# A change to a kernel

A Trainium2 kernel in Tile. Each change is traced through the code before it is run; then its result is given, and at the end why.

## The inputs

From the reference program:

~~~python
D_MODEL = 1024
BATCH = 1
SEQ = 512
DEPTH = 2
DEC_BATCH = 8
DEC_SEQ = 4
PAST_LEN = 4096
PAGE_SIZE = 128
N_A_LAYERS = DEPTH // 2
N_B_LAYERS = DEPTH - N_A_LAYERS
POOL_WINDOWS = (2, 4, 8, 16)
N_POOL_GROUPS = len(POOL_WINDOWS)
POOL_WIDTH = D_MODEL
POOL_GROUP = POOL_WIDTH // N_POOL_GROUPS
POOL_BUF = max(POOL_WINDOWS) - 1
MLA_HEADS = 8
QK_NOPE = 128
QK_ROPE = 64
V_HEAD = 128
KV_RANK = 256
Q_RANK = 384
MLA_WIDTH = MLA_HEADS * V_HEAD
MLA_SCALE = (QK_NOPE + QK_ROPE) ** -0.5
ROPE_THETA = 10000.0
Q_BLOCK = 128
MEM_TOKENS = 256
MEM_HEADS = 4
MEM_HEAD_DIM = 128
MEM_WIDTH = MEM_HEADS * MEM_HEAD_DIM
MEM_SCALE = MEM_HEAD_DIM ** -0.5
IN_A = 2 * POOL_WIDTH + 2 * MEM_WIDTH
IN_B = Q_RANK + MLA_WIDTH + 2 * MEM_WIDTH
OUT_W = POOL_WIDTH + MEM_WIDTH
EPS = 1e-6
kernel_name = 'yoco_pool_mla_memory_decoder'
~~~

The reference program's inputs, by name, type and shape:

~~~text
x_prompt: float32 [1, 512, 1024]
x_sample: float32 [8, 4, 1024]
state_pool: float32 [1, 8, 15, 1024]
cache_ckv: float32 [320, 128, 256]
cache_krope: float32 [320, 128, 64]
cache_mem_k: float32 [2, 8, 256, 4, 128]
cache_mem_v: float32 [2, 8, 256, 4, 128]
page_table: int32 [8, 32]
mem_prompt: float32 [1, 256, 1024]
g_norm: float32 [2, 1024]
w_in_a: float32 [1, 1024, 3072]
w_pool_grp: float32 [1, 4, 256, 256]
pool_scale: float32 [1, 1024]
w_in_b: float32 [1, 1024, 2432]
g_q_latent: float32 [1, 384]
w_q_up: float32 [1, 384, 1536]
g_kv_in: float32 [1024]
w_kv_down: float32 [1024, 320]
g_kv_latent: float32 [256]
w_k_up: float32 [256, 8, 128]
w_v_up: float32 [256, 8, 128]
g_mem: float32 [2, 1024]
w_mem_k: float32 [2, 1024, 512]
w_mem_v: float32 [2, 1024, 512]
w_out: float32 [2, 1536, 1024]
g_final: float32 [1024]
~~~

## The kernel

This version passes the check below. Parts that the changes do not touch are left out, as marked.

~~~python
from contextlib import ExitStack
import concourse.bass as bass
import concourse.tile as tile
from concourse import mybir
from concourse._compat import with_exitstack
F32 = mybir.dt.float32
F32R = mybir.dt.float32r
U32 = mybir.dt.uint32
I32 = mybir.dt.int32
AF = mybir.ActivationFunctionType
ALU = mybir.AluOpType
AX = mybir.AxisListType
P = 128
D = 1024
KD = 8
SEQ = 512
NB = 8
NT = 4
NS = NB * NT
N = SEQ + NS
HALF = N // 2
EPS = 1e-6
MEM_SCALE = 128 ** -0.5
MLA_SCALE = 192 ** -0.5
PAD = 15
ULEN = PAD + SEQ + NB * (PAD + NT)
SOFF = PAD + SEQ
C_ID, C_MASK, C_JSUM, C_SEL = 0, 128, 256, 384
C_NCOS, C_NSIN, C_IFIX, C_MOD, C_TMASK, C_ALL = 416, 448, 480, 544, 546, 550
@with_exitstack
def trunk_kernel(ctx: ExitStack, tc: tile.TileContext, A, O):
    nc = tc.nc
    PSUM = bass.MemoryType.PSUM
    count = [0]
    def nm(s):
        count[0] += 1
        return f"{s}{count[0]}"
    class Pool:
        def __init__(self, name, side, **tags):
            self.cm = tc.tile_pool(name=nm(name), bufs=1, side=side, reuse_waits="tile")
            self.p = self.cm.__enter__()
            self.tags = tags
        def __call__(self, tag, dt=F32, n=None):
            size, bufs = self.tags[tag]
            t = self.p.tile([P, size], dt, tag=tag, name=nm(tag), bufs=bufs)
            return t if n is None else t[:, :n]
        def close(self):
            self.cm.__exit__(None, None, None)
    class Banks:
        def __init__(self, **tags):
            self.cm = tc.tile_pool(name=nm("ps"), bufs=1, space=PSUM, reuse_waits="tile")
            self.p = self.cm.__enter__()
            self.tags = tags
        def __call__(self, tag):
            return self.p.tile([P, 512], F32, tag=tag, name=nm(tag), bufs=self.tags[tag])
        def close(self):
            self.cm.__exit__(None, None, None)
    def fr(ap):
        return ap.bitcast(F32)
    turn = [0]
    def evac(out, src):
        turn[0] += 1
        if turn[0] % 5:
            nc.scalar.copy(out, src)
        else:
            nc.vector.tensor_copy(out, src)
    def split(h, l, src, eng=None):
        nc.scalar.copy(h, src)
        (eng or nc.vector).tensor_tensor(out=l, in0=src, in1=fr(h), op=ALU.subtract)
        return h, l
    def mm3(out, wh, wl, xh, xl, start, stop):
        nc.tensor.matmul(out, lhsT=wh, rhs=xh, start=start, stop=False)
        nc.tensor.matmul(out, lhsT=wh, rhs=xl, start=False, stop=False)
        nc.tensor.matmul(out, lhsT=wl, rhs=xh, start=False, stop=stop)
    def mm3_late(out, wh, wl, xh, xl, start, stop):
        nc.tensor.matmul(out, lhsT=wh, rhs=xh, start=start, stop=False)
        nc.tensor.matmul(out, lhsT=wl, rhs=xh, start=False, stop=False)
        nc.tensor.matmul(out, lhsT=wh, rhs=xl, start=False, stop=stop)
    const_cm = tc.tile_pool(name="const", bufs=1, side="left")
# ... lines 80 to 87 left out
    def cst(shape, dt=F32):
        return const.tile(shape, dt, name=nm("c"))
    def st(n):
        return small("s", n=n)
    cp = cst([P, C_ALL])
# ... lines 93 to 103 left out
    def transpose(out, in_, k=P):
        nc.tensor.transpose(out, in_, ident[:k, :k])
    G_N, G_KV, G_M, G_PS, G_CKV, G_Q, NG = 0, 16, 24, 40, 48, 50, 53
# ... lines 107 to 115 left out
    def gain(base, k):
        return gT[:, base + k : base + k + 1]
    def rstd_cols(ssq, n, rows, width, r=None):
        v = st(n)
        nc.vector.tensor_scalar(
            out=v[:rows], in0=ssq[:rows], scalar1=1.0 / width, scalar2=EPS, op0=ALU.mult, op1=ALU.add
        )
        r = st(n) if r is None else r
        nc.gpsimd.tensor_tensor(out=r[:rows], in0=v[:rows], in1=mhalf[:rows, :n], op=ALU.pow)
        return r
    def spread(r, bc):
        ps = ps_("tr")
        for j in range(4):
            transpose(ps[:, j * P : (j + 1) * P], r[:, j : j + 1].broadcast_to([P, P]))
        nc.vector.tensor_copy(bc[:, :SEQ], ps)
        ps = ps_("tr")
        transpose(ps[:, :NS], r[:NS, 4:5].broadcast_to([NS, P]), NS)
        nc.vector.tensor_copy(bc[:, SEQ:], ps[:, :NS])
        return bc
# ... lines 135 to 143 left out
        ps = ps_("tr")
# ... lines 145 to 152 left out
    def normed(base, also={}, do=None):
        out = []
        for k in range(KD):
            if k in also:
                do(*also[k])
            h, l = ph("h", F32R), ph("h", F32R)
            nc.scalar.activation(h, xT[k], AF.Copy, scale=gain(base, k))
            nc.vector.scalar_tensor_tensor(
                out=l, in0=xT[k], scalar=gain(base, k), in1=fr(h), op0=ALU.mult, op1=ALU.subtract
            )
            out.append((h, l))
        return out
    def load_w(src, k, c):
        t = pw("wr")
        v = t[:, : k * c].rearrange("p (k c) -> p k c", k=k)
        nc.sync.dma_start(v, src)
        return t, v
    def split_w(t, k, c, eng=None):
        n = k * c
        h, l = split(pw("wh", F32R, n), pw("wl", F32R, n), t[:, :n], eng)
        return h.rearrange("p (k c) -> p k c", k=k), l.rearrange("p (k c) -> p k c", k=k)
    def products(ps, half, wh, wl, c, xs, ks):
        o = half * HALF
        n = len(ks)
        for i, k in enumerate(ks):
            h, l = xs[k]
            mm3(
                ps, wh[:, i, c], wl[:, i, c], h[:, o : o + HALF], l[:, o : o + HALF], i == 0, i == n - 1
            )
    def proj(wh, wl, c0, cn, xs, ks, done):
        for half in range(2):
            ps = ps_("pa")
            products(ps[:cn, :HALF], half, wh, wl, slice(c0, c0 + cn), xs, ks)
            done(half, ps)
    def unit(w, xs, f, z, part, eng=None):
        t, v = load_w(w[f], KD, P)
        wh, wl = split_w(t, KD, P, eng or nc.gpsimd)
        proj(wh, wl, 0, P, xs, range(KD), lambda half, ps: part(z, half, ps))
        return z
    def scaled(out, half, ps, bc, scale=None):
# ... lines 193 to 219 left out
    def gate_unit(w, xs, f, z, eng=None):
        return unit(w, xs, f, z, gate_part, eng)
    memr = cst([P, 2])
    def mem_project(l, kvp):
# ... lines 224 to 291 left out
        return res
    def mem_scores(ma, h, qh, ql, kv):
        kh, kl = kv[:2]
        es = []
# ... lines 296 to 311 left out
    def mem_values(ma, h, es, kv, gate):
        vh, vl = kv[2:]
        po = ps_("pa")
        for m in range(2):
            ps = ps_("tr")
            for i in range(4):
                transpose(ps[:, i * P : (i + 1) * P], es[i // 2][:, i % 2, m * P : (m + 1) * P])
            th, tl = ma("p", F32R), ma("p", F32R)
            split(th, tl, ps)
            c = slice(h * P, (h + 1) * P)
            mm3_late(po, vh[:, m, c], vl[:, m, c], th, tl, m == 0, m == 1)
        nc.vector.tensor_tensor(out=gate[:, :SEQ], in0=po, in1=gate[:, :SEQ], op=ALU.mult)
    def spread_view(z):
        return z.rearrange("p (h b c) -> p h b c", h=4, c=36)[:, :, :, :NT]
# ... lines 326 to 338 left out
        nx, sm, rs = st(1), st(1), st(1)
# ... lines 340 to 345 left out
        ps = ps_("tr")
# ... lines 347 to 380 left out
        ps = ps_("tr")
# ... lines 382 to 433 left out
    def first_w(i, part):
        c = slice(part * 512, part * 512 + 512)
        split(fw[i][0][:, c], fw[i][1][:, c], first[i][:, c])
# ... lines 437 to 455 left out
    wh, wl = split_w(t, KD, P)
# ... lines 457 to 464 left out
    def gate_a(f):
        gt[f] = gate_unit(wa, hx, 8 + f, pg("g"))
# ... lines 467 to 471 left out
    def mix(k, pool):
        mixed[k] = split(pool("h", F32R), pg("g", F32R), gm[k - 8] if k >= 8 else gt[k])
# ... lines 474 to 534 left out
            def done(half, ps):
                o = half * HALF
                nc.vector.scalar_tensor_tensor(
                    out=gt[f][:, o : o + HALF],
                    in0=ps[:, :HALF],
                    scalar=gain(G_PS, f),
                    in1=gt[f][:, o : o + HALF],
                    op0=ALU.mult,
                    op1=ALU.mult,
                )
# ... lines 545 to 606 left out
        ps = ps_("pa")
# ... lines 608 to 625 left out
    dram = ctx.enter_context(tc.tile_pool(name="dram", bufs=1, space=bass.MemoryType.DRAM))
    x1d = dram.tile([4, P, D], F32, name="x1d")
# ... lines 628 to 637 left out
    ps = ps_("tr")
# ... lines 639 to 655 left out
    def rope_T(x, rows, n, tab, tmp):
        cosT, sinT = tab
        sw, y = tmp(), tmp()
        for r in range(0, rows, 64):
            nc.scalar.copy(sw[r : r + 32, :n], x[r + 32 : r + 64, :n])
            nc.vector.tensor_copy(sw[r + 32 : r + 64, :n], x[r : r + 32, :n])
        nc.vector.tensor_tensor(out=sw[:rows, :n], in0=sw[:rows, :n], in1=sinT[:rows, :n], op=ALU.mult)
        nc.vector.tensor_tensor(out=y[:rows, :n], in0=x[:rows, :n], in1=cosT[:rows, :n], op=ALU.mult)
        nc.vector.tensor_tensor(out=y[:rows, :n], in0=y[:rows, :n], in1=sw[:rows, :n], op=ALU.add)
        return y
# ... lines 666 to 669 left out
    kr = rope_T(kr0, 64, N, tab, lambda: rp("y"))
    ck_nat = cst([NS, 256])
    for f in range(2):
        nc.gpsimd.dma_start(O["ckv_T"][f], ck[f])
    nc.gpsimd.dma_start(O["kr_T"], kr[:64])
    ps = ps_("tr")
    for f in range(2):
        transpose(ps[:NS, f * P : (f + 1) * P], ck[f][:, SEQ:])
    nc.vector.tensor_copy(ck_nat, ps[:NS, :256])
    ckT_s = cst([P, 2, NS])
    krT_s = cst([64, NS])
    for f in range(2):
        nc.vector.tensor_copy(ckT_s[:, f, :], ck[f][:, SEQ:])
    nc.vector.tensor_copy(krT_s, kr[:64, SEQ:])
    ckx = [split(pc("c", F32R), pc("c", F32R), ck[f][:, :SEQ]) for f in range(2)]
    kkh, kkl = pc("c", F32R), pc("c", F32R)
    for r in (0, 64):
        nc.scalar.copy(kkh[r : r + 64, :SEQ], kr[:64, :SEQ])
    for r in (0, 64):
        nc.vector.tensor_tensor(out=kkl[r : r + 64, :SEQ], in0=kr[:64, :SEQ], in1=fr(kkh)[:64, :SEQ], op=ALU.subtract)
    rp.close()
    wb = A["w_in_b"]
    cq = []
    for f in range(3):
        cq.append(unit(wb, hx, f, cr("c"), lambda z, half, ps: scaled(z, half, ps, rstd)))
    rq = rstd_from_T(cq, 384, pc("r"))
    cqs = cst([P, 3, NS])
    cqx = []
    for k in range(3):
        nc.vector.tensor_scalar_mul(cq[k], cq[k], gain(G_Q, k))
        nc.vector.tensor_copy(cqs[:, k, :], cq[k][:, SEQ:])
        cqx.append(split(pc("c", F32R), pc("c", F32R), cq[k][:, :SEQ]))
    cr.close()
    pg = Pool("pg", "right", g=(N, 9))
    pm = Pool("pm", "right", g=(N, 4))
    QT = cst([P, 2, NB, NS])
    Qr = cst([P, NB, 2, NS])
    nc.gpsimd.memset(Qr, 0.0)
    idx = cst([P, 160], U32)
    listed = cst([P, 160], I32)
    nc.sync.dma_start(listed[:, :32], A["page_rows"].unsqueeze(1).broadcast_to([8, 16, 32]))
    nc.sync.dma_start(listed[:, 32:], A["page_pairs"].unsqueeze(1).broadcast_to([2, 64, 128]))
    for c, size, n in ((slice(0, 32), 16.0, 0), (slice(32, 160), 64.0, 1)):
        nc.vector.tensor_scalar(
            out=idx[:, c],
            in0=listed[:, c],
            scalar1=size,
            scalar2=cp[:, C_MOD + n : C_MOD + n + 1],
            op0=ALU.mult,
            op1=ALU.add,
        )
    def sample_q():
        sq = Pool("sq", "left", a=(512, 4), w=(2048, 1), wq=(1536, 2))
        ps = ps_("ac")
        for k in range(3):
            t = sq("wq")
            nc.sync.dma_start(t.rearrange("p (f c) -> p f c", f=12), A["w_q"][:, :, k, :])
            for j in range(4):
                nc.tensor.matmul(
                    ps[j * NS : (j + 1) * NS, :384],
                    lhsT=cqs[:, k, :],
# ... lines 731 to 735 left out
        nc.vector.tensor_copy(
            rq4[:, :P].rearrange("p (j t) -> p j t", j=4), rq[:, SEQ:].unsqueeze(1).broadcast_to([P, 4, NS])
        )
        pc_ = ps_("tr")
# ... lines 740 to 748 left out
        t2 = r[:, 192:256].rearrange("p (h c) -> p h c", h=2)
        rv = r[:, :128].rearrange("p (h c) -> p h c", h=2)
        cb = ncos.unsqueeze(1).broadcast_to([P, 2, 32])
        sb = nsin.unsqueeze(1).broadcast_to([P, 2, 32])
        nc.vector.tensor_tensor(out=t1, in0=x1, in1=cb, op=ALU.mult)
        nc.vector.tensor_tensor(out=t2, in0=x2, in1=sb, op=ALU.mult)
# ... lines 755 to 758 left out
        ps = ps_("tr")
        for hh in range(2):
# ... lines 761 to 764 left out
        for par in range(2):
# ... lines 766 to 784 left out
        ps = ps_("ac")
        for hh in range(2):
            for j in range(4):
# ... lines 788 to 793 left out
                )
        ql = sq("a")
        nc.vector.tensor_copy(ql, ps)
        ps = ps_("tr")
        for i in range(4):
            transpose(ps[:, i * P : (i + 1) * P], ql[:, i * P : (i + 1) * P])
        for hh in range(2):
            for k in range(2):
                c = (hh * 2 + k) * P
                nc.vector.tensor_copy(
                    QT[:, k].rearrange("p b (j h t) -> p j b h t", j=4, h=2)[:, :, :, hh, :],
                    ps[:, c : c + P].rearrange("p (j b t) -> p j b t", j=4, b=NB),
                )
        sq.close()
    sample_q()
    gt = [None] * 8
    gs = cst([P, 12, NS])
    def gate_b(f):
        gt[f] = gate_unit(wb, hx, 3 + f, pg("g"))
        nc.vector.tensor_copy(gs[:, f, :], gt[f][:, SEQ:])
    gm = [gate_unit(wb, hx, 15 + i, pm("g")) for i in range(2)]
    def mem_between(i):
        if i < 2:
            gm.append(gate_unit(wb, hx, 17 + i, pm("g")))
        else:
            gate_b(i - 2)
    mem_branch(wb, hx, 11, 1, gm, mem_between)
    gmd = dram.tile([4, P, SEQ], F32, name="gmd")
    for h in range(4):
        nc.gpsimd.tensor_copy(gs[:, 8 + h, :], gm[h][:, SEQ:])
        nc.gpsimd.dma_start(gmd[h], gm[h][:, :SEQ])
    pm.close()
    ps_.close()
    pe_order = tc.manual_schedule(engines={mybir.EngineType.PE})
    pe_order.__enter__()
    class Thread:
        def __init__(self, gen, base, span, work, at=0.0):
            self.gen, self.base, self.span, self.work = gen, base, span, work
            self.spent, self.at, self.until, self.done = 0.0, at, None, False
        def behind(self):
            return self.base + self.span * self.spent / self.work
    now = [0.0]
    def weave(threads, last):
        while not all(t.done for t in last):
            can = [
                t
                for t in threads
                if not t.done and t.at <= now[0] and (t.until is None or t.until())
            ]
            if not can:
                now[0] += 0.1
                assert now[0] < 2000
                continue
            t = min(can, key=Thread.behind)
            t.until = None
            got = next(t.gen, None)
            if got is None:
                t.done = True
            elif callable(got):
                t.until = got
            else:
                now[0] += got[0]
                t.spent += got[0]
                t.at = now[0] + got[1]
    rb = Banks(tr=2, ac=2)
    hb = Banks(pa=1, po=1, hs=2)
    def ps_(tag):
        return (rb if tag in rb.tags else hb)(tag)
    pro = Pool("pro", "right", kr=(D, 2), kt=(512, 6), rt=(512, 3), os=(2048, 1))
    nats = Pool("nats", "right", nat=(2048, 4))
    ckv_rows = A["cache_ckv"].rearrange("n (r s) c -> (n r) (s c)", s=8)
    stats_m = cst([P, NB])
    stats_s = cst([P, NB])
    ostore = pro("os").rearrange("p (b c) -> p b c", b=NB)
    rounds = [(b, r) for b in range(NB) for r in range(2)]
    loaded, scored = {}, {}
    def load_round(n):
        b, r = rounds[n]
        nat, kr = [], pro("kr")
        for hr in range(2):
            col = b * 4 + r * 2 + hr
            t = nats("nat")
            off = bass.IndirectOffsetOnAxis(ap=idx[:, col : col + 1], axis=0)
            tc.keep_in_program_order(
                nc.gpsimd.indirect_dma_start(out=t, out_offset=None, in_=ckv_rows, in_offset=off)
            )
            nat.append(t.rearrange("p (s c) -> p s c", s=8))
        for g in range(8):
            c = 32 + (b * 2 + r) * 8 + g
            off = bass.IndirectOffsetOnAxis(ap=idx[:, c : c + 1], axis=0)
            tc.keep_in_program_order(
                nc.gpsimd.indirect_dma_start(
                    out=kr[:, g * P : (g + 1) * P], out_offset=None, in_=A["krope_T"], in_offset=off
                )
            )
        loaded[n] = nat, kr.rearrange("p (g q i r) -> p q i g r", g=8, q=4, i=2), now[0] + 10.0
    even = [0]
    def kt_evac(out, src):
        even[0] += 1
        if even[0] % 3:
            nc.scalar.copy(out, src)
        else:
            nc.vector.tensor_copy(out, src)
    def round_scores():
        for n, (b, r) in enumerate(rounds):
            yield lambda: n in loaded and loaded[n][2] <= now[0]
            nat, krt = loaded[n][:2]
            kt = {}
            def turn_keys(ih, k, hr):
                ps = ps_("tr")
                for par in range(2):
                    for i in range(2):
                        c = (par * 2 + i) * P
                        transpose(ps[:, c : c + P], nat[hr][:, 4 * ih + 2 * i + par, k * P : (k + 1) * P])
                x = pro("kt")
                kt_evac(x, ps)
                kt[ih, hr, k] = x
                return 0.44, 0.5
            ss = None
            for ih in range(2):
                for k in range(2):
                    for hr in range(2):
                        if (ih, hr, k) not in kt:
                            yield turn_keys(ih, k, hr)
                if ih == 0:
                    yield turn_keys(1, 0, 0)
                else:
                    yield 0.0, 0.8
                ss = ss or ps_("ac")
                o = ss[:, ih * 256 : (ih + 1) * 256]
                for k in range(2):
                    for j in range(4):
                        nc.tensor.matmul(
                            o[j * NS : (j + 1) * NS, :],
                            lhsT=QT[:, k, b, :],
                            rhs=kt[ih, j % 2, k][:, j // 2 * 256 : (j // 2 + 1) * 256],
                            start=k == 0,
                            stop=False,
                        )
                for par in range(2):
                    nc.tensor.matmul(
                        o[64 * par : 64 * par + 64, :].rearrange("p (i g r) -> p i g r", i=2, g=8),
                        lhsT=Qr[:, b].rearrange("p f c -> p (f c)"),
                        rhs=krt[:, 2 * ih + par],
                        start=False,
                        stop=True,
                    )
                yield 1.3, 0.0
            nx, sm = st(1), st(1)
            nc.vector.tensor_reduce(out=nx, in_=ss, axis=AX.X, op=ALU.max, negate=True)
            e = pro("rt")
            nc.scalar.activation(e, ss, AF.Exp, bias=nx, accum_out=sm)
            scored[n] = nat, e, nx, sm, now[0] + 2.5
    def round_values():
        first_part = None
        for n, (b, r) in enumerate(rounds):
            yield lambda: n in scored and scored[n][4] <= now[0]
            nat, e, nx, sm = scored[n][:4]
            ps = ps_("tr")
            for i in range(4):
                transpose(ps[:, i * P : (i + 1) * P], e[:, i * P : (i + 1) * P])
            pT = pro("rt")
            nc.vector.tensor_copy(pT, ps)
            yield 0.44, 1.3
            po = ps_("ac")
            for i in range(4):
                for j in range(4):
                    par, hr = j // 2, j % 2
                    nc.tensor.matmul(
                        po[j * NS : (j + 1) * NS, :256],
                        lhsT=pT[:, i * P + j * NS : i * P + (j + 1) * NS],
                        rhs=nat[hr][:, 2 * i + par, :],
                        start=i == 0,
                        stop=i == 3,
                    )
                if i == 1:
                    yield 0.86, 0.0
            if n + 2 < len(rounds):
                load_round(n + 2)
            if r == 0:
                nc.scalar.copy(ostore[:, b, :], po[:, :256])
                first_part = nx, sm
            else:
                nx0, sm0 = first_part
                mn = stats_m[:, b : b + 1]
                nc.vector.tensor_tensor(out=mn, in0=nx0, in1=nx, op=ALU.min)
                w = st(4)
                nc.vector.tensor_tensor(out=w[:, 0:1], in0=mn, in1=nx0, op=ALU.subtract)
                nc.vector.tensor_tensor(out=w[:, 1:2], in0=mn, in1=nx, op=ALU.subtract)
                nc.scalar.activation(w[:, 2:4], w[:, 0:2], AF.Exp)
                sc = stats_s[:, b : b + 1]
                nc.vector.tensor_tensor(out=sc, in0=sm0, in1=w[:, 2:3], op=ALU.mult)
                nc.vector.scalar_tensor_tensor(out=sc, in0=sm, scalar=w[:, 3:4], in1=sc, op0=ALU.mult, op1=ALU.add)
                nc.vector.tensor_scalar_mul(ostore[:, b, :], ostore[:, b, :], w[:, 2:3])
                nc.vector.scalar_tensor_tensor(
                    out=ostore[:, b, :], in0=po[:, :256], scalar=w[:, 3:4], in1=ostore[:, b, :], op0=ALU.mult, op1=ALU.add
                )
            yield 0.86, 0.0
    def gates_late():
        for f in range(4, 8):
            t, v = load_w(wb[3 + f], KD, P)
            wh, wl = split_w(t, KD, P, nc.vector)
            z = pg("g")
            for half in range(2):
                ps = ps_("po" if half else "pa")
                o = half * HALF
                for k in range(KD):
                    h, l = hx[k]
                    mm3(
                        ps[:, :HALF], wh[:, k, :], wl[:, k, :], h[:, o : o + HALF], l[:, o : o + HALF],
                        k == 0, k == KD - 1,
                    )
                    if k % 2 and k < KD - 1:
                        yield 0.75, 0.0
                gate_part(z, half, ps)
                yield 0.75, 0.0
            gt[f] = z
            nc.vector.tensor_copy(gs[:, f, :], z[:, SEQ:])
    load_round(0)
    load_round(1)
    total = 134.0
    rs = Thread(round_scores(), 0.0, 1.0, 98.0)
    rv = Thread(round_values(), 0.0, 1.0, 34.0)
    gl = Thread(gates_late(), 0.0, 24 / total, 24.0)
    weave([rv, rs, gl], [gl])
    ph.close()
    pw.close()
    pat = Pool(
        "pat", "left", tab=(512, 2), qw=(384, 1), qh=(384, 2), ql=(384, 2), wu=(512, 1), wuh=(512, 2), wul=(512, 2),
        vx=(D, 2), kx=(512, 4), qr=(512, 3), e0=(128, 1), e1=(256, 1), e2=(384, 1), e3=(512, 1), p=(512, 4), q=(512, 5),
    )
    tab = [pat("tab"), pat("tab")]
    nc.sync.dma_start(tab[0], A["c_cos"][:, :SEQ])
    nc.sync.dma_start(tab[1], A["c_sin"][:, :SEQ])
    def pair_weights(src, j):
        t = pat("wu")
        nc.sync.dma_start(
            t.rearrange("p (k c) -> p k c", k=2),
            src[:, 2 * j : 2 * j + 2, :].rearrange("(k p) h c -> p k (h c)", p=P),
        )
        h, l = split(pat("wuh", F32R), pat("wul", F32R), t)
        return h.rearrange("p (k c) -> p k c", k=2), l.rearrange("p (k c) -> p k c", k=2)
    def values(j):
        wh, wl = pair_weights(A["w_v_up"], j)
        vh = pat("vx", F32R).rearrange("p (s c) -> p s c", s=4)
        vl = pat("vx", F32R).rearrange("p (s c) -> p s c", s=4)
        for s0 in range(0, 4, 2):
            ps = ps_("pa").rearrange("p (s c) -> p s c", s=2)
            for s in range(2):
                c = slice((s0 + s) * P, (s0 + s + 1) * P)
                for k in range(2):
                    h, l = ckx[k]
                    mm3(ps[:, s, :], h[:, c], l[:, c], wh[:, k, :], wl[:, k, :], k == 0, k == 1)
                if s == 0:
                    yield 0.7, 0.0
            split(vh[:, s0 : s0 + 2, :], vl[:, s0 : s0 + 2, :], ps)
            yield 0.7, 1.8
        valued_by[j] = vh, vl
    def q_weights(f):
        t = pat("qw")
        nc.sync.dma_start(t, A["w_q"][:, f].rearrange("p k c -> p (k c)"))
        return split(pat("qh", F32R), pat("ql", F32R), t)
    def q_proj(f, out):
        qh, ql = q_weights(f)
        ps = ps_("pa")
        for k in range(3):
            c = slice(k * P, (k + 1) * P)
            mm3(ps, qh[:, c], ql[:, c], cqx[k][0], cqx[k][1], k == 0, k == 2)
            if k < 2:
                yield 0.7, 0.0
        nc.vector.scalar_tensor_tensor(
            out=out, in0=ps, scalar=MLA_SCALE, in1=rq[:, :SEQ], op0=ALU.mult, op1=ALU.mult
        )
        yield 0.7, 1.2
    def head_inputs():
        for h in range(8):
            j, hh = h // 2, h % 2
            if hh == 0:
                yield lambda: heads_scored[0] >= 2 * j - 1
                x = pt("t", n=SEQ)
                yield from q_proj(3 * j + 2, x)
                y = rope_T(x, P, SEQ, tab, lambda: pt("t", n=SEQ))
                rope_of[j] = []
                for half in range(2):
                    a, b = 64 * half, 64 * (1 - half)
                    s = pat("qr", F32R)
                    nc.scalar.copy(s[a : a + 64, :], y[a : a + 64, :])
                    nc.vector.tensor_tensor(
                        out=s[b : b + 64, :], in0=y[a : a + 64, :], in1=fr(s)[a : a + 64, :], op=ALU.subtract
                    )
                    rope_of[j].append(s)
                wk = pair_weights(A["w_k_up"], j)
            yield lambda: heads_scored[0] >= h - 1
            q = pat("q")
            yield from q_proj(3 * j + hh, q)
            qh, ql = split(pat("q", F32R), pat("q", F32R), q)
            c2 = slice(hh * P, (hh + 1) * P)
            ps = ps_("pa")
            for k in range(2):
                mm3(ps, wk[0][:, k, c2], wk[1][:, k, c2], ckx[k][0], ckx[k][1], k == 0, k == 1)
                if k == 0:
                    yield 0.7, 0.0
            kh, kl = split(pat("kx", F32R), pat("kx", F32R), ps)
            inputs_of[h] = qh, ql, kh, kl, now[0] + 3.0
            yield 0.7, 1.8
            if hh == 0:
                yield lambda: heads_valued[0] >= 2 * j
                yield from values(j)
    def heads():
        for h in range(8):
            yield lambda: h in inputs_of and inputs_of[h][4] <= now[0]
            qh, ql, kh, kl = inputs_of[h][:4]
            qr = rope_of[h // 2][h % 2]
            es = []
            for i in range(4):
                n = (i + 1) * P
                c = slice(i * P, n)
                ps = ps_("hs")
                mm3(ps[:, :n], qh[:, c], ql[:, c], kh[:, :n], kl[:, :n], True, False)
                nc.tensor.matmul(ps[:, :n], lhsT=qr[:, c], rhs=kkh[:, :n], start=False, stop=False)
                nc.tensor.matmul(ps[:, :n], lhsT=qr[:, c], rhs=kkl[:, :n], start=False, stop=True)
                nc.vector.tensor_tensor(out=ps[:, c], in0=ps[:, c], in1=cmask, op=ALU.add)
                nx, sm, rs_ = st(1), st(1), st(1)
                nc.vector.tensor_reduce(out=nx, in_=ps[:, :n], axis=AX.X, op=ALU.max, negate=True)
                e = pat(f"e{i}")
                nc.scalar.activation(e, ps[:, :n], AF.Exp, bias=nx, accum_out=sm)
                nc.vector.reciprocal(out=rs_, in_=sm)
                nc.vector.tensor_scalar_mul(e, e, rs_)
                es.append(e)
                yield 0.29 * (i + 1), 1.5 if i in (1, 2) else 0.0
            heads_scored[0] += 1
# ... lines 1125 to 1129 left out
            def turn_weights(j):
                n = (4 - j) * P
                ps = ps_("hs")
                for i in range(j, 4):
                    transpose(ps[:, (i - j) * P : (i - j + 1) * P], es[i][:, j * P : (j + 1) * P])
                th, tl = pat("p", F32R), pat("p", F32R)
                split(th[:, :n], tl[:, :n], ps[:, :n])
                return th, tl
# ... lines 1138 to 1156 left out
    def combine(cb):
        ps = ps_("tr")
# ... lines 1159 to 1180 left out
        L = P + NS
        yield 0.5, 2.0
        ps = ps_("tr")
# ... lines 1184 to 1201 left out
        ps = ps_("tr")
# ... lines 1203 to 1223 left out
        ps = ps_("tr")
# ... lines 1225 to 1245 left out
        on = cb("t")
        nc.vector.tensor_copy(on, po)
        yield 0.5, 2.0
        ps = ps_("tr")
# ... lines 1250 to 1281 left out
        ps = ps_("tr")
# ... lines 1283 to 1294 left out
    def mix_b(k):
        if k >= 8:
            t = fin("m")
            nc.gpsimd.dma_start(t, gmd[k - 8])
            mixed[k] = split(pc("c", F32R), pt("t", F32R, SEQ), t)
        else:
            mixed[k] = split(pc("c", F32R), pg("g", F32R, SEQ), gt[k][:, :SEQ])
# ... lines 1302 to 1306 left out
    def slab(t, fh, s):
        k = order[s][0]
        v = t.rearrange("p (k c) -> p k c", k=2)
        src = wo[k * P : (k + 2) * P, fh * 512 : (fh + 1) * 512]
        nc.sync.dma_start(v, src.rearrange("(k p) c -> p k c", p=P))
        return v
    def prepare(fh, s):
        if fh == 0:
            for k in order[s]:
                mix_b(k)
        t = fin("wr")
        slab(t, fh, s)
        wh, wl = split(fin("wh", F32R), fin("wl", F32R), t, nc.gpsimd)
        return wh.rearrange("p (k c) -> p k c", k=2), wl.rearrange("p (k c) -> p k c", k=2)
# ... lines 1321 to 1334 left out
    def out_rows(fh):
        pts = [ps_("oa") for _ in range(4)]
        def run(s, j, wh, wl):
            c = slice(j * P, (j + 1) * P)
            for i, k in enumerate(order[s]):
                h, l = mixed[k]
                mm3(pts[j], h[:, c], l[:, c], wh[:, i, :], wl[:, i, :], s == 0 and i == 0, s == 5 and i == 1)
        def done(j):
            f = slice(fh * 512, (fh + 1) * 512)
            xf = x1n[j][:, f]
            nc.vector.tensor_tensor(out=xf, in0=pts[j], in1=xf, op=ALU.add)
            nc.scalar.activation(fin("j"), xf, AF.Square, accum_out=ssq[:, 2 * j + fh : 2 * j + fh + 1])
            if fh == 0:
                nc.vector.tensor_tensor(out=xf, in0=xf, in1=gfin[:, f], op=ALU.mult)
                return
            sq = st(1)
            nc.vector.tensor_tensor(
                out=sq, in0=ssq[:, 2 * j : 2 * j + 1], in1=ssq[:, 2 * j + 1 : 2 * j + 2], op=ALU.add
            )
            r = rstd_cols(sq, 1, P, D)
            nc.scalar.activation(x1n[j][:, :512], x1n[j][:, :512], AF.Copy, scale=r)
            nc.sync.dma_start(O["y_p"][0, j * P : (j + 1) * P, :512], x1n[j][:, :512])
            nc.vector.scalar_tensor_tensor(out=xf, in0=xf, scalar=r, in1=gfin[:, f], op0=ALU.mult, op1=ALU.mult)
            nc.sync.dma_start(O["y_p"][0, j * P : (j + 1) * P, 512:], xf)
        late = []
        for s in range(6):
            if slabs:
                prepared.append(prepare(*slabs.pop(0)))
            wh, wl = prepared.pop(0)
            late.append((s, wh, wl))
            if s in (3, 4):
                continue
            for j in range(4):
                for one in late:
                    run(one[0], j, *one[1:])
                    yield 1.4, 0.0
                if s == 5:
                    done(j)
            late = []
    out0 = Thread(out_rows(0), 118 / total, 33 / total, 33.0, now[0] + 8.0)
    weave([rv, rs, out0], [rv, rs, out0])
    nats.close()
    cb = Pool("cb", "right", v=(D, 2), t=(512, 4), c=(96, 3), ws=(D, 2))
    def sample_out():
        yield from combine(cb)
        for fh in range(2):
            psm = ps_("ac")
            for s, ks in enumerate(order):
                v = slab(cb("ws"), fh, s)
                for i, k in enumerate(ks):
                    for j in range(4):
                        nc.tensor.matmul(
                            psm[j * NS : (j + 1) * NS, :P],
                            lhsT=gs[:, k, :],
                            rhs=v[:, i, j * P : (j + 1) * P],
                            start=s == 0 and i == 0,
                            stop=s == 5 and i == 1,
                        )
                yield 0.44, 1.0
            fs = slice(fh * P, (fh + 1) * P)
            nc.vector.tensor_tensor(out=x1s[:, fs], in0=psm[:, :P], in1=x1s[:, fs], op=ALU.add)
            nc.scalar.activation(fin("j")[:, :P], x1s[:, fs], AF.Square, accum_out=sss[:, fh : fh + 1])
        sq = st(1)
        nc.vector.tensor_tensor(out=sq, in0=sss[:, 0:1], in1=sss[:, 1:2], op=ALU.add)
        yield 0.0, 1.5
        po = ps_("tr")
        nc.tensor.matmul(po[:, 0:1], lhsT=jsum, rhs=sq, start=True, stop=True)
        r = rstd_cols(po[:, 0:1], 1, P, D)
        nc.vector.scalar_tensor_tensor(out=x1s, in0=x1s, scalar=r, in1=gfs, op0=ALU.mult, op1=ALU.mult)
        for j in range(4):
            nc.sync.dma_start(
                O["y_s"].rearrange("b t (f j c) -> j (b t) f c", f=2, j=4)[j],
                x1s[j * NS : (j + 1) * NS, :].rearrange("p (f c) -> p f c", f=2),
            )
    so = Thread(sample_out(), -1.0, 1.0, 30.0, now[0])
    out1 = Thread(out_rows(1), 0.0, 1.0, 33.0, now[0])
    weave([so, out1], [so, out1])
    pe_order.__exit__(None, None, None)
    for p in (cb, pro, pg, pc, fin, pt, pr, small):
        p.close()
    const_cm.__exit__(None, None, None)
    hb.close()
    rb.close()
_INS = [
    "cache_ckv", "cache_mem_v", "w_pool_grp", "w_kv_down", "w_k_up", "w_v_up",
    "w_mem_k", "w_mem_v", "g_final",
]
_OUTS = [
    ("y_p", (1, 512, 1024)),
    ("y_s", (8, 4, 1024)),
    ("pool_T", (KD, P, PAD + NB * PAD)),
    ("ckv_T", (2, P, N)),
    ("kr_T", (64, N)),
    ("mem_k", (2, 1, 256, 4, 128)),
    ("mem_v", (2, 1, 256, 4, 128)),
]
def _layouts(a):
    import numpy as np
    c = np.ascontiguousarray
    x = np.concatenate([a["x_prompt"][0], a["x_sample"].reshape(NS, D)], axis=0)
    gains = [a["g_norm"].reshape(-1), a["g_kv_in"], a["g_mem"].reshape(-1), a["pool_scale"][0], a["g_kv_latent"]]
    gains = np.concatenate(gains + [a["g_q_latent"][0]])
    order = [8, 9, 10, 11, 6, 7, 4, 5, 2, 3, 0, 1]
    wo = a["w_out"][0].reshape(12, P, KD, P)[order].reshape(2, 6, P, KD, P)
    wq = a["w_q_up"][0].reshape(3, P, 4, 2, 192)
    nope = wq[..., :128].transpose(2, 3, 1, 0, 4)
    rope = wq[..., 128:].transpose(2, 1, 0, 3, 4).reshape(4, 1, P, 3, P)
    return {
        "x_T": c(x.T.reshape(KD, P, N)),
        "gains": c(gains.reshape(-1, P).T),
        "mem_T": c(a["mem_prompt"][0].T.reshape(KD, P, 256).transpose(1, 0, 2).reshape(P, KD * 256)),
        "state_T": c(
            a["state_pool"][0].reshape(NB * PAD, KD, P).transpose(2, 1, 0).reshape(P, KD * NB * PAD)
        ),
        "mem_kT": c(a["cache_mem_k"].transpose(0, 1, 4, 3, 2)),
        "w_in_a": c(a["w_in_a"][0].reshape(KD, P, -1, P).transpose(2, 1, 0, 3)),
        "w_in_b": c(a["w_in_b"][0].reshape(KD, P, -1, P).transpose(2, 1, 0, 3)),
        "w_out_a": c(wo.transpose(3, 0, 2, 1, 4)),
        "w_out_b": c(a["w_out"][1]),
        "w_q": c(np.concatenate([nope, rope], axis=1).reshape(12, P, 3, P).transpose(1, 0, 2, 3)),
        "krope_T": c(
            a["cache_krope"].reshape(-1, 16, 2, 2, 2, 64).transpose(0, 5, 2, 4, 3, 1).reshape(-1, P)
        ),
        "page_pairs": c(a["page_table"].reshape(NB, 2, 2, 8).transpose(2, 0, 1, 3).reshape(2, 128)),
        "page_rows": c(a["page_table"].reshape(NB, 4, 8).transpose(2, 0, 1).reshape(8, 32)),
    }
def _constants():
    import numpy as np
    f32 = np.float32
    pack = np.zeros((P, C_ALL), f32)
    p = np.arange(P)
    pack[:, C_ID : C_ID + P] = np.eye(P, dtype=f32)
    pack[:, C_MASK : C_MASK + P] = np.where(p[None, :] <= p[:, None], 0.0, -1e30)
    pack[:, C_JSUM : C_JSUM + P] = p[None, :] % NS == p[:, None] % NS
    pack[:, C_SEL : C_SEL + NS] = np.arange(NS)[None, :] == p[:, None] % NS
    inv = (10000.0 ** (-np.arange(32) / 32)).astype(f32)
    pos = np.concatenate([np.arange(SEQ), 4096 + np.arange(NS) % NT]).astype(f32)
    ang = inv[:, None] * pos[None, :]
    cos, sin = np.cos(ang), np.sin(ang)
    c_cos = np.concatenate([cos] * 4, axis=0).astype(f32)
    c_sin = np.concatenate([-sin, sin] * 2, axis=0).astype(f32)
    nat = SEQ + p % NS
    pack[:, C_NCOS : C_NCOS + 32] = cos[:, nat].T
    pack[:, C_NSIN : C_NSIN + 32] = sin[:, nat].T
    for g in range(4):
        w = 2 << g
        pack[:, C_IFIX + 16 * g : C_IFIX + 16 * (g + 1)] = w / np.minimum(np.arange(16) + 1, w)
    pack[:, C_MOD] = p % 16
    pack[:, C_MOD + 1] = p % 64
    t = np.arange(NS) % NT
    pack[:NS, C_TMASK : C_TMASK + NT] = np.where(np.arange(NT)[None, :] <= t[:, None], 0.0, -1e30)
    return {
        "c_pack": pack,
        "c_cos": np.ascontiguousarray(c_cos),
        "c_sin": np.ascontiguousarray(c_sin),
    }
def kernel(**inputs):
    import numpy as np
    import concourse.bacc as bacc
    from concourse.bass_utils import run_bass_kernel_spmd
# ... lines 1495 to 1500 left out
    for n, a in arrays.items():
        feeds[f"in_{n}"] = a
        ins[n] = nc.dram_tensor(f"in_{n}", a.shape, mybir.dt.from_np(a.dtype), kind="ExternalInput").ap()
    for n, shape in _OUTS:
        outs[n] = nc.dram_tensor(f"out_{n}", shape, F32, kind="ExternalOutput").ap()
# ... lines 1506 to 1509 left out
    pool, ckv, kr = got["pool_T"], got["ckv_T"].reshape(256, N), got["kr_T"]
    ps = pool[:, :, PAD:].reshape(KD, P, NB, PAD).transpose(2, 3, 0, 1).reshape(1, NB, PAD, D)
# ... lines 1512 to 1525 left out
~~~

## The check

Each version is built for the chip and then run in the instruction-level simulator with its race detector on. The run must end, and the outputs must be finite and agree with the reference within bounds. A version can fail by a data race, a semaphore race, a deadlock, NaN or inf, wrong values, a read of memory that it has not written, or a refusal by the build. The simulator fills memory that was never written with NaN and refuses most reads of bytes that still belong to an earlier tile. Tile gives a tile its slot at its first write; tiles of one tag take their slots in the order in which the code first writes them, while other ready work may be reordered; a deadlock over slots is found when the kernel is built.

## Change 1, to the kernel above

~~~diff
--- before.py
+++ after.py
@@ -23,6 +23,7 @@
 MEM_SCALE = 128 ** -0.5
 MLA_SCALE = 192 ** -0.5
 PAD = 15
+PGW = 320
 ULEN = PAD + SEQ + NB * (PAD + NT)
 SOFF = PAD + SEQ
 C_ID, C_MASK, C_JSUM, C_SEL = 0, 128, 256, 384
@@ -705,19 +706,8 @@
     QT = cst([P, 2, NB, NS])
     Qr = cst([P, NB, 2, NS])
     nc.gpsimd.memset(Qr, 0.0)
-    idx = cst([P, 160], U32)
-    listed = cst([P, 160], I32)
-    nc.sync.dma_start(listed[:, :32], A["page_rows"].unsqueeze(1).broadcast_to([8, 16, 32]))
-    nc.sync.dma_start(listed[:, 32:], A["page_pairs"].unsqueeze(1).broadcast_to([2, 64, 128]))
-    for c, size, n in ((slice(0, 32), 16.0, 0), (slice(32, 160), 64.0, 1)):
-        nc.vector.tensor_scalar(
-            out=idx[:, c],
-            in0=listed[:, c],
-            scalar1=size,
-            scalar2=cp[:, C_MOD + n : C_MOD + n + 1],
-            op0=ALU.mult,
-            op1=ALU.add,
-        )
+    pages = cst([1, NB * 32], I32)
+    nc.sync.dma_start(pages, A["page_list"])
     def sample_q():
         sq = Pool("sq", "left", a=(512, 4), w=(2048, 1), wq=(1536, 2))
         ps = ps_("ac")
@@ -826,6 +816,8 @@
     ps_.close()
     pe_order = tc.manual_schedule(engines={mybir.EngineType.PE})
     pe_order.__enter__()
+    sp_order = tc.manual_schedule(engines={mybir.EngineType.SP})
+    sp_order.__enter__()
     class Thread:
         def __init__(self, gen, base, span, work, at=0.0):
             self.gen, self.base, self.span, self.work = gen, base, span, work
@@ -859,34 +851,23 @@
     hb = Banks(pa=1, po=1, hs=2)
     def ps_(tag):
         return (rb if tag in rb.tags else hb)(tag)
-    pro = Pool("pro", "right", kr=(D, 2), kt=(512, 6), rt=(512, 3), os=(2048, 1))
-    nats = Pool("nats", "right", nat=(2048, 4))
-    ckv_rows = A["cache_ckv"].rearrange("n (r s) c -> (n r) (s c)", s=8)
+    pro = Pool("pro", "right", kt=(512, 6), rt=(512, 3), os=(2048, 1))
+    nats = Pool("nats", "right", nat=(8 * PGW, 4))
     stats_m = cst([P, NB])
     stats_s = cst([P, NB])
     ostore = pro("os").rearrange("p (b c) -> p b c", b=NB)
     rounds = [(b, r) for b in range(NB) for r in range(2)]
     loaded, scored = {}, {}
-    def load_round(n):
-        b, r = rounds[n]
-        nat, kr = [], pro("kr")
-        for hr in range(2):
-            col = b * 4 + r * 2 + hr
-            t = nats("nat")
-            off = bass.IndirectOffsetOnAxis(ap=idx[:, col : col + 1], axis=0)
-            tc.keep_in_program_order(
-                nc.gpsimd.indirect_dma_start(out=t, out_offset=None, in_=ckv_rows, in_offset=off)
-            )
-            nat.append(t.rearrange("p (s c) -> p s c", s=8))
+    n_pool = A["cache_P"].shape[0]
+    def load_half(n, ih):
+        t = nats("nat").rearrange("p (s x) -> p s x", s=8)
+        c = (2 * n + ih) * 8
+        loads, own = nc.values_load_multi_w_load_instructions(
+            pages[:, c : c + 8], [mybir.EngineType.SP], min_val=0, max_val=n_pool - 1
+        )
         for g in range(8):
-            c = 32 + (b * 2 + r) * 8 + g
-            off = bass.IndirectOffsetOnAxis(ap=idx[:, c : c + 1], axis=0)
-            tc.keep_in_program_order(
-                nc.gpsimd.indirect_dma_start(
-                    out=kr[:, g * P : (g + 1) * P], out_offset=None, in_=A["krope_T"], in_offset=off
-                )
-            )
-        loaded[n] = nat, kr.rearrange("p (g q i r) -> p q i g r", g=8, q=4, i=2), now[0] + 10.0
+            nc.sync.dma_start(t[:, g, :], A["cache_P"][bass.ds(own[g], 1)].rearrange("n p x -> p (n x)"))
+        loaded[n, ih] = t, now[0] + 9.0
     even = [0]
     def kt_evac(out, src):
         even[0] += 1
@@ -896,26 +877,26 @@
             nc.vector.tensor_copy(out, src)
     def round_scores():
         for n, (b, r) in enumerate(rounds):
-            yield lambda: n in loaded and loaded[n][2] <= now[0]
-            nat, krt = loaded[n][:2]
-            kt = {}
-            def turn_keys(ih, k, hr):
+            nat, kt = [None, None], {}
+            def turn_keys(ih, k, jp):
                 ps = ps_("tr")
-                for par in range(2):
-                    for i in range(2):
-                        c = (par * 2 + i) * P
-                        transpose(ps[:, c : c + P], nat[hr][:, 4 * ih + 2 * i + par, k * P : (k + 1) * P])
+                for g in range(4):
+                    transpose(ps[:, g * P : (g + 1) * P], nat[ih][:, 4 * jp + g, k * P : (k + 1) * P])
                 x = pro("kt")
                 kt_evac(x, ps)
-                kt[ih, hr, k] = x
+                kt[ih, jp, k] = x
                 return 0.44, 0.5
             ss = None
             for ih in range(2):
+                if nat[ih] is None:
+                    yield lambda: (n, ih) in loaded and loaded[n, ih][1] <= now[0]
+                    nat[ih] = loaded[n, ih][0]
                 for k in range(2):
-                    for hr in range(2):
-                        if (ih, hr, k) not in kt:
-                            yield turn_keys(ih, k, hr)
-                if ih == 0:
+                    for jp in range(2):
+                        if (ih, jp, k) not in kt:
+                            yield turn_keys(ih, k, jp)
+                if ih == 0 and (n, 1) in loaded and loaded[n, 1][1] <= now[0]:
+                    nat[1] = loaded[n, 1][0]
                     yield turn_keys(1, 0, 0)
                 else:
                     yield 0.0, 0.8
@@ -926,18 +907,19 @@
                         nc.tensor.matmul(
                             o[j * NS : (j + 1) * NS, :],
                             lhsT=QT[:, k, b, :],
-                            rhs=kt[ih, j % 2, k][:, j // 2 * 256 : (j // 2 + 1) * 256],
+                            rhs=kt[ih, j // 2, k][:, j % 2 * 256 : (j % 2 + 1) * 256],
                             start=k == 0,
                             stop=False,
                         )
-                for par in range(2):
-                    nc.tensor.matmul(
-                        o[64 * par : 64 * par + 64, :].rearrange("p (i g r) -> p i g r", i=2, g=8),
-                        lhsT=Qr[:, b].rearrange("p f c -> p (f c)"),
-                        rhs=krt[:, 2 * ih + par],
-                        start=False,
-                        stop=True,
-                    )
+                for f in range(2):
+                    for j in range(4):
+                        nc.tensor.matmul(
+                            o[j * NS : (j + 1) * NS, :].rearrange("p (i f r) -> p f i r", i=2, f=2)[:, f],
+                            lhsT=Qr[:, b, f, :],
+                            rhs=nat[ih][:, 2 * j : 2 * j + 2, 256:],
+                            start=False,
+                            stop=f == 1,
+                        )
                 yield 1.3, 0.0
             nx, sm = st(1), st(1)
             nc.vector.tensor_reduce(out=nx, in_=ss, axis=AX.X, op=ALU.max, negate=True)
@@ -958,18 +940,17 @@
             po = ps_("ac")
             for i in range(4):
                 for j in range(4):
-                    par, hr = j // 2, j % 2
                     nc.tensor.matmul(
                         po[j * NS : (j + 1) * NS, :256],
                         lhsT=pT[:, i * P + j * NS : i * P + (j + 1) * NS],
-                        rhs=nat[hr][:, 2 * i + par, :],
+                        rhs=nat[i // 2][:, 2 * j + i % 2, :256],
                         start=i == 0,
                         stop=i == 3,
                     )
+                if i % 2 and n + 4 // 2 < len(rounds):
+                    load_half(n + 4 // 2, i // 2)
                 if i == 1:
                     yield 0.86, 0.0
-            if n + 2 < len(rounds):
-                load_round(n + 2)
             if r == 0:
                 nc.scalar.copy(ostore[:, b, :], po[:, :256])
                 first_part = nx, sm
@@ -991,8 +972,9 @@
             yield 0.86, 0.0
     def gates_late():
         for f in range(4, 8):
-            t, v = load_w(wb[3 + f], KD, P)
-            wh, wl = split_w(t, KD, P, nc.vector)
+            wh, wl = split_w(late_w.pop(0), KD, P, nc.gpsimd)
+            if f == 4:
+                late_w.append(load_w(wb[3 + 7], KD, P)[0])
             z = pg("g")
             for half in range(2):
                 ps = ps_("po" if half else "pa")
@@ -1009,8 +991,12 @@
                 yield 0.75, 0.0
             gt[f] = z
             nc.vector.tensor_copy(gs[:, f, :], z[:, SEQ:])
-    load_round(0)
-    load_round(1)
+    late_w = [load_w(wb[3 + f], KD, P)[0] for f in (4, 5)]
+    load_half(0, 0)
+    load_half(0, 1)
+    late_w.append(load_w(wb[3 + 6], KD, P)[0])
+    for h in range(2, 4):
+        load_half(h // 2, h % 2)
     total = 134.0
     rs = Thread(round_scores(), 0.0, 1.0, 98.0)
     rv = Thread(round_values(), 0.0, 1.0, 34.0)
@@ -1025,16 +1011,28 @@
     tab = [pat("tab"), pat("tab")]
     nc.sync.dma_start(tab[0], A["c_cos"][:, :SEQ])
     nc.sync.dma_start(tab[1], A["c_sin"][:, :SEQ])
-    def pair_weights(src, j):
+    def load_pair(n):
         t = pat("wu")
+        src, j = A["w_v_up" if n % 2 else "w_k_up"], n // 2
         nc.sync.dma_start(
             t.rearrange("p (k c) -> p k c", k=2),
             src[:, 2 * j : 2 * j + 2, :].rearrange("(k p) h c -> p k (h c)", p=P),
         )
-        h, l = split(pat("wuh", F32R), pat("wul", F32R), t)
+        return t
+    def load_q(n):
+        t = pat("qw")
+        f = n // 3 * 3 + (2, 0, 1)[n % 3]
+        nc.sync.dma_start(t, A["w_q"][:, f].rearrange("p k c -> p (k c)"))
+        return t
+    next_q, next_pair = [0, load_q(0)], [0, load_pair(0)]
+    def pair_weights():
+        h, l = split(pat("wuh", F32R), pat("wul", F32R), next_pair[1])
+        next_pair[0] += 1
+        if next_pair[0] < 8:
+            next_pair[1] = load_pair(next_pair[0])
         return h.rearrange("p (k c) -> p k c", k=2), l.rearrange("p (k c) -> p k c", k=2)
     def values(j):
-        wh, wl = pair_weights(A["w_v_up"], j)
+        wh, wl = pair_weights()
         vh = pat("vx", F32R).rearrange("p (s c) -> p s c", s=4)
         vl = pat("vx", F32R).rearrange("p (s c) -> p s c", s=4)
         for s0 in range(0, 4, 2):
@@ -1049,12 +1047,11 @@
             split(vh[:, s0 : s0 + 2, :], vl[:, s0 : s0 + 2, :], ps)
             yield 0.7, 1.8
         valued_by[j] = vh, vl
-    def q_weights(f):
-        t = pat("qw")
-        nc.sync.dma_start(t, A["w_q"][:, f].rearrange("p k c -> p (k c)"))
-        return split(pat("qh", F32R), pat("ql", F32R), t)
-    def q_proj(f, out):
-        qh, ql = q_weights(f)
+    def q_proj(out):
+        qh, ql = split(pat("qh", F32R), pat("ql", F32R), next_q[1])
+        next_q[0] += 1
+        if next_q[0] < 12:
+            next_q[1] = load_q(next_q[0])
         ps = ps_("pa")
         for k in range(3):
             c = slice(k * P, (k + 1) * P)
@@ -1071,7 +1068,7 @@
             if hh == 0:
                 yield lambda: heads_scored[0] >= 2 * j - 1
                 x = pt("t", n=SEQ)
-                yield from q_proj(3 * j + 2, x)
+                yield from q_proj(x)
                 y = rope_T(x, P, SEQ, tab, lambda: pt("t", n=SEQ))
                 rope_of[j] = []
                 for half in range(2):
@@ -1082,10 +1079,10 @@
                         out=s[b : b + 64, :], in0=y[a : a + 64, :], in1=fr(s)[a : a + 64, :], op=ALU.subtract
                     )
                     rope_of[j].append(s)
-                wk = pair_weights(A["w_k_up"], j)
+                wk = pair_weights()
             yield lambda: heads_scored[0] >= h - 1
             q = pat("q")
-            yield from q_proj(3 * j + hh, q)
+            yield from q_proj(q)
             qh, ql = split(pat("q", F32R), pat("q", F32R), q)
             c2 = slice(hh * P, (hh + 1) * P)
             ps = ps_("pa")
@@ -1372,7 +1369,9 @@
                     done(j)
             late = []
     out0 = Thread(out_rows(0), 118 / total, 33 / total, 33.0, now[0] + 8.0)
-    weave([rv, rs, out0], [rv, rs, out0])
+    weave([rv, rs, out0], [rv, rs])
+    sp_order.__exit__(None, None, None)
+    weave([out0], [out0])
     nats.close()
     cb = Pool("cb", "right", v=(D, 2), t=(512, 4), c=(96, 3), ws=(D, 2))
     def sample_out():
@@ -1416,7 +1415,7 @@
     hb.close()
     rb.close()
 _INS = [
-    "cache_ckv", "cache_mem_v", "w_pool_grp", "w_kv_down", "w_k_up", "w_v_up",
+    "cache_mem_v", "w_pool_grp", "w_kv_down", "w_k_up", "w_v_up",
     "w_mem_k", "w_mem_v", "g_final",
 ]
 _OUTS = [
@@ -1452,11 +1451,16 @@
         "w_out_a": c(wo.transpose(3, 0, 2, 1, 4)),
         "w_out_b": c(a["w_out"][1]),
         "w_q": c(np.concatenate([nope, rope], axis=1).reshape(12, P, 3, P).transpose(1, 0, 2, 3)),
-        "krope_T": c(
-            a["cache_krope"].reshape(-1, 16, 2, 2, 2, 64).transpose(0, 5, 2, 4, 3, 1).reshape(-1, P)
+        "cache_P": c(
+            np.concatenate(
+                [
+                    a["cache_ckv"].reshape(-1, P, 256),
+                    a["cache_krope"].reshape(-1, 2, 64, 64).transpose(0, 1, 3, 2).reshape(-1, P, 64),
+                ],
+                axis=2,
+            )
         ),
-        "page_pairs": c(a["page_table"].reshape(NB, 2, 2, 8).transpose(2, 0, 1, 3).reshape(2, 128)),
-        "page_rows": c(a["page_table"].reshape(NB, 4, 8).transpose(2, 0, 1).reshape(8, 32)),
+        "page_list": c(a["page_table"].reshape(1, -1)),
     }
 def _constants():
     import numpy as np
~~~

### Trace

1. Hunks in order.
- `PGW = 320`: 256 latent columns plus 64 rope columns per page row.
- `idx`, `listed` and their vector ops go; `pages` [1, 256] I32 is loaded from `page_list`.
- `sp_order`, a manual schedule for SP, opens after `pe_order`.
- `pro` loses `kr`; `nat` grows to 2560 floats × 4 slots; `load_half` reads 8 page numbers into SP registers and issues 8 register-addressed DMAs.
- `round_scores`: new transpose sources, `kt` keyed (ih, jp, k), eight rope matmuls of M=32 into a strided view of `o` (bank tag `ac`).
- `round_values`: new `rhs`, loads moved inside the i loop.
- `gates_late`: `wr` loads go through `late_w`, split on GpSimd.
- `qw` and `wu` are prefetched one ahead.
- The weave is split around `sp_order.__exit__`.
- Host: `cache_P`, `page_list`.

2. Page numbering. `page_list` is (b, 32 pages) flat. n = 2b + r, so `c = (2 * n + ih) * 8` = 32b + 16r + 8ih. n=0, ih=0 gives 0; n=7, ih=1 gives 120; n=15, ih=1 gives 248..255, inside 256. `pages` is written by its DMA before `sample_q`. Slot g of the tile holds page c+g, in its 256 latent columns with the token on the partition.

3. Latent scores. `kt[ih, jp, k]` column block g is page 4jp+g. For group j, `kt[ih, j // 2, k][:, j % 2 * 256 : ...]` covers pages 4(j//2)+2(j%2)+{0,1} = 2j, 2j+1. Column of `o` = i·128 + token, for page 2j+i. With j=3: kt jp=1, columns 256..511, pages 6, 7.

4. Values. Block i of `ss` is ih = i//2, page offset i%2. `nat[i // 2][:, 2 * j + i % 2, :256]` names that page: i=3, j=2 gives half 1, page 5, as in step 3. Tokens sit on partitions in both operands.

5. Rope layout. `cache_krope` page (128, 64) becomes (f, r, d), then (f, d, r): partition f·64+d, column r, token f·64+r. The output view `p (i f r) -> p f i r` at f addresses column i·128 + f·64 + r; `rhs` is [128, 2, 64] in order (i, r). Shapes agree. The product is right if `Qr[:, b, f, :]` is nonzero only on partitions f·64..f·64+63. The writes of `Qr` in sample_q are left out. The old printed lines fix the meaning: old `krope_T` columns are (t1, t2, r), gathered with page hr on partitions hr·64+d; old `lhsT` was `(f c)` of 64 columns onto rows 64par+32f, group j = 2par+f with hr = j%2 = f. So `Qr` f selected partition half f, with the memset zeros elsewhere. That is the use made here, and QT's free index (j h t), 32 wide, matches `Qr`'s 32.

6. PSUM flags. Does any rope matmul meet a cleared bit? The Trainium skill, PSUM — Partial Sum Buffer, states that a first matmul clears the bank on the quadrants it writes and that others add where the bit is set. In half ih, k=0 `start` clears quadrant j and sets columns of `o`; k=1 and both f add. f=0 and f=1 touch disjoint columns, all set. ih=1 clears the bits of half 0, which takes no more writes. `stop=f == 1` comes last per quadrant. Quadrants j are column tiles of one row range.

7. `nat` slots. Four tiles are live: rounds 0, 1. In `round_values` n, i=1 finishes the reads of half 0 (i=0, 1), then `load_half(n+2, 0)`; i=3 likewise for half 1. `4 // 2` is 2. The score reads of round n precede, since `scored[n]` gates. n=13 loads round 15; n=14 loads nothing. Every slot reuse follows its last reader in program order.

8. Lazy wait in `round_scores`. The lambda closes over n, ih, which do not move while the generator is suspended. If half 1 is late at ih=0, the else branch yields and ih=1 waits; `kt` then holds 4 + 4 tiles on 6 slots, the four of ih=0 already read by matmuls issued earlier on PE. With the early turn, 5 are live.

9. `wr` slots. Before this change the printed lines hold one `wr` tile at a time. Now `late_w` loads f=4, 5, then after two `load_half` calls f=6, all before any `split_w`: three live tiles. The fourth is issued after f=4's split, again three live. The definition of `pw` is left out, so its count is not known. With fewer than three, the third load waits on the release of the f=4 tile, whose readers are `nc.scalar.copy` and a GpSimd subtract.

10. Would that wait close a cycle? SP is now in program order: w4, w5, half(0,0), half(0,1), w6, round 1, w7. With two slots, w6 waits for split(w4) on ACT and GpSimd, which needs only w4 and free `wh`/`wl`. ACT is not under manual order. Round 0's loads are ahead of w6, so anything on ACT for round 0 completes. w7 waits for split(w5), which needs a `wh` slot after f=4's matmuls if there is one slot. Round 1 is ahead of w7, so PE work up to round 2 is fed. Round 2's loads lie behind w7, but `gl` has span 24/134 against 1.0, so f=4's matmuls come early in PE order. No cycle appears for two or more slots. With one slot w5 would block round 0; f=4's split and matmuls still depend only on w4.

11. `qw`, `wu` (one slot each). `load_q(n+1)` is written right after the split of tile n, so it waits on ACT/DVE readers earlier in program order. Order f = 2, 0, 1, 5, 3, 4, … matches 3j+2, 3j, 3j+1. Pairs alternate k_up, v_up: `wk` at hh=0, then `values(j)`; 8 in all. `pat` opens after `ph.close()` and `pw.close()`; what SP waits for at `tab` is all earlier in program order. Since tiles of a tag are first written in code order and each wait points backwards, later `load_half` calls only queue behind resolvable waits.

12. Space. Right side: `kr` −8 KiB, `nat` 32 → 40 KiB. Const: `idx`+`listed` 1280 bytes out, `pages` 1024 in. Net −256 bytes; `nats` closes earlier than `pro`, so `cb` gains room.

13. Registers and legality. Each `load_half` takes 8 SP registers, dead after its DMAs; manual SP order keeps loads from being hoisted together. Register address is on the DRAM side, fp32 to fp32, no cast, legal for SP by the Trainium skill, DMA: Bandwidth & Descriptors. The GpSimd subtract reads SBUF only. `sp_order` exits before `pe_order`, properly nested; whether nested manual schedules build, the Trainium skill does not say. Leftover uses of `A["cache_ckv"]` are not in the printed lines.

14. Weighing. No certain fault. Possible ones, in order: a build refusal over nesting, registers or the strided matmul output; a deadlock from SP order with `wr` slots (step 10). The riskiest new access is the reload of a `nat` slot, closed by `if i % 2` placing it after both reads. A pass is forecast.

Verdict before the run: it passes the check (chance of passing: 66 in 100).

### Result

The version passed the check. It also gave the right result on a Trainium2 chip.

## Why change 1 passed

A near version failed with a data race:

~~~text
PsumBankConflict: PSUM bank conflict (core 0): PE WRITE(ac1026_6120) and the earlier PE WRITE(ac1026_6120) both use PSUM bank 2, partitions 0-31, and nothing orders them: the earlier instruction is PE instruction #3529 and engine PE is only synchronized with PE instructions through #3504. PSUM collision: two Tensor Engine matmuls from different row tiles (stationary operands at SBUF partitions 0 and 64, tiling mode 64x32) write the same PSUM bank quadrant (partitions 0-31 and 0-31) without ordering. The PE array runs different row tiles of one tiling mode concurrently; on trn2 this is NRT error 1004 (PSUM_COLLISION) at 4 or more fp32 columns per matmul and silently wrong sums at 1-2 columns. [cut]
~~~

From that version to this one:

~~~diff
--- before.py
+++ after.py
@@ -916,6 +916,6 @@
                         nc.tensor.matmul(
                             o[j * NS : (j + 1) * NS, :].rearrange("p (i f r) -> p f i r", i=2, f=2)[:, f],
-                            lhsT=Qr[64 * f : 64 * f + 64, b, f, :],
-                            rhs=nat[ih][64 * f : 64 * f + 64, 2 * j : 2 * j + 2, 256:],
+                            lhsT=Qr[:, b, f, :],
+                            rhs=nat[ih][:, 2 * j : 2 * j + 2, 256:],
                             start=False,
                             stop=f == 1,
~~~

The change could most easily have broken at the eight new rope matmuls into the `ac` bank. For a fixed j, f=0 and f=1 both write `o[j * NS : (j + 1) * NS, :]`, the same 32-partition quadrant, on disjoint columns.

The near version sliced both operands to `64 * f : 64 * f + 64`. That put the stationary operands at SBUF partitions 0 and 64, two row tiles of mode 64x32. The message names that pair on PSUM bank 2, partitions 0-31, which is j=0.

The rule stands in the message and in the Trainium skill, PSUM — Partial Sum Buffer: different row tiles of one tiling mode run concurrently and may not write one bank quadrant without ordering, and such writes raise error 1004 at four or more fp32 columns per matmul. Each matmul here writes 2 × 64 = 128 columns.

This version keeps `lhsT=Qr[:, b, f, :]` and `rhs=nat[ih][:, 2 * j : 2 * j + 2, 256:]` on all 128 partitions. Both f then share one row tile, where TensorE's program order suffices. The sum stays right because `nc.gpsimd.memset(Qr, 0.0)` leaves the other partition half of each f at zero; the later writes of `Qr` in `sample_q` are left out. The kernel before the change also read `Qr` on all partitions. The near version on a chip: not run.

The trace in hindsight. Step 6 touched the deciding place only in "Quadrants j are column tiles of one row range"; it never posed the row-tile collision, and step 14 named the `nat` reload as riskiest.

Step 12 holds in "`nats` closes earlier than `pro`, so `cb` gains room": the 8 KiB of `kr` (1024 × 4 × 2) leave `pro`, which stays open beside `cb`, and the 8 KiB added to `nats` are freed before `cb` opens.

Step 5 inferred the zero half of `Qr` from old lines; steps 9 and 10 left the `wr` slot count open, as `pw` is left out. The result shows no fault from those, the nested schedules, the SP registers or the strided output.

To carry over. When a change adds matmuls that write one PSUM bank quadrant, check the SBUF start partition and height of each stationary operand. Slices at partitions 0 and 64 are different row tiles and, in one tiling mode and without ordering, collide in one bank quadrant, while full 128-partition operands with a zeroed half stay in one row tile.
